# A change to a kernel

A Trainium2 kernel in Tile for eight cores. Each change is traced through the code before it is run; then its result is given, and at the end why.

## The inputs

From the reference program:

~~~python
D_MODEL = 1024
BATCH = 1
SEQ = 4096
DEPTH = 1
CHUNK = 64
MIX_WIDTH = D_MODEL
POOL_WIDTH = MIX_WIDTH // 2
ATTN_WIDTH = MIX_WIDTH - POOL_WIDTH
POOL_WINDOWS = (2, 4, 8, 16)
N_POOL_GROUPS = len(POOL_WINDOWS)
POOL_GROUP_DIM = POOL_WIDTH // N_POOL_GROUPS
HEAD_DIM = 64
N_HEADS = ATTN_WIDTH // HEAD_DIM
LEFT_CHUNKS = 8
BAND = (LEFT_CHUNKS + 1) * CHUNK
MAX_REL = 64
N_REL = 2 * MAX_REL + 1
IN_PROJ_WIDTH = 2 * POOL_WIDTH + 4 * ATTN_WIDTH
EPS = 1e-6
MASK_VALUE = -1e30
kernel_name = "hybrid_pool_chunkattn_block"
_drawn_inputs = setup_float32
def setup_float32(seed: int = 0) -> dict:
    key = jax.random.key(0)
    ks = jax.random.split(key, 9)
    x = jax.random.normal(ks[0], (BATCH, SEQ, D_MODEL), jnp.float32)
    norm_gain = 1.0 + 0.02 * jax.random.normal(ks[1], (DEPTH, D_MODEL), jnp.float32)
    w_in = jax.random.normal(ks[2], (DEPTH, D_MODEL, IN_PROJ_WIDTH), jnp.float32) * D_MODEL ** -0.5
    pool_w = jax.random.normal(ks[3], (DEPTH, N_POOL_GROUPS, POOL_GROUP_DIM, POOL_GROUP_DIM), jnp.float32) * POOL_GROUP_DIM ** -0.5
    pool_scale = 1.0 + 0.02 * jax.random.normal(ks[4], (DEPTH, POOL_WIDTH), jnp.float32)
    rel_bias = 0.5 * jax.random.normal(ks[5], (DEPTH, N_HEADS, N_REL), jnp.float32)
    w_out = jax.random.normal(ks[6], (DEPTH, MIX_WIDTH, D_MODEL), jnp.float32) * MIX_WIDTH ** -0.5
    final_norm_gain = 1.0 + 0.02 * jax.random.normal(ks[7], (D_MODEL,), jnp.float32)
    return {"x": x, "norm_gain": norm_gain, "w_in": w_in, "pool_w": pool_w,
            "pool_scale": pool_scale, "rel_bias": rel_bias, "w_out": w_out,
            "final_norm_gain": final_norm_gain}
def setup_float32(seed=0):
    import zlib
    import numpy as np
    out = dict(_drawn_inputs(seed))
    spreads = {}
    factors = {'norm_gain': 5.269, 'pool_scale': 8.0, 'rel_bias': 4.543, 'final_norm_gain': 2.862}
    for name, (base, spread) in spreads.items():
        noise = np.random.default_rng([zlib.crc32(name.encode()), seed]).standard_normal(out[name].shape)
        drawn = base * np.exp(spread * noise) if base else spread * noise
        out[name] = __import__('jax').numpy.asarray(drawn.astype(out[name].dtype))
    for name, factor in factors.items():
        out[name] = (out[name] * factor).astype(out[name].dtype)
    return out
def setup_inputs():
    return {k: jnp.asarray(v).astype(jnp.bfloat16) for k, v in setup_float32(0).items()}
~~~

## The kernel

This version passes the check below.

~~~python
from contextlib import ExitStack
import numpy as np
from concourse import bass, mybir
from concourse.libnrt import (
    PhysicalAddress,
    get_dma_mask_from_physical,
    logical_to_physical_core_id,
)
from concourse.masks import make_identity
BF = mybir.dt.bfloat16
F32 = mybir.dt.float32
ACTF = mybir.ActivationFunctionType
ALU = mybir.AluOpType
AX = mybir.AxisListType
ENG = mybir.EngineType
NEG = -1e30
def input_shard_spec():
    return {"x": (None, ("core_a", "core_b", "hbm"), None)}
def _peer(arm, r):
    lg = arm.logical - arm.logical % 8 + r
    phys = logical_to_physical_core_id(lg, arm.node_id_4)
    pa = PhysicalAddress.from_phys(phys, node_id=arm.node_id_4)
    return pa, get_dma_mask_from_physical(arm.pa.phys, phys)
def _engines(arm, src, dst):
    lg = arm.logical - arm.logical % 8
    a = logical_to_physical_core_id(lg + src, arm.node_id_4)
    b = logical_to_physical_core_id(lg + dst, arm.node_id_4)
    return bin(get_dma_mask_from_physical(a, b)).count("1")
def _tables():
    mask = np.zeros((8, 8, 2, 16), np.float32)
    for core in range(8):
        for c in range(8):
            loc = 8 + c
            for kc in range(16):
                ok = loc - 8 <= kc <= loc and (core > 0 or kc >= 8)
                far = kc <= loc - 2 - (c % 2)
                mask[core, c, 0, kc] = 0.0 if ok else NEG
                mask[core, c, 1, kc] = 1.0 if ok and far else 0.0
    onehot = np.zeros((8, 4, 8, 64), np.float32)
    for c in range(8):
        onehot[c, :, c] = 1.0
    onehot = onehot.astype(mybir.dt.np(BF)).reshape(8, 4, 512)
    cnt = np.zeros((8, 65), np.float32)
    for core in range(8):
        for g in range(4):
            w = 2 << g
            for t in range(16):
                cnt[core, g * 16 + t] = 1.0 / (min(w, t + 1) if core == 0 else w)
        cnt[core, 64] = 0.0 if core == 0 else 1.0
    return mask, onehot, cnt
def kernel(tc, ins, outs):
    nc = tc.nc
    x, w_in, w_out = ins["x"], ins["w_in"], ins["w_out"]
    out = outs[0]
    pid = nc.sync.partition_id()
    mask_np, onehot_np, cnt_np = _tables()
    mask_d = nc.inline_tensor(mask_np, name="mask_tab")
    onehot_d = nc.inline_tensor(onehot_np, name="onehot_tab")
    cnt_d = nc.inline_tensor(cnt_np, name="cnt_tab")
    e_d = nc.dram_tensor("bias_ext", [8, 320], BF)
    with (
        tc.sbuf_pool(name="const", bufs=1) as cp,
        tc.sbuf_pool(name="wts", bufs=3) as wp,
        tc.sbuf_pool(name="work", bufs=2) as sp,
        tc.psum_pool(name="ps", bufs=1) as pp,
        ExitStack() as ctx,
    ):
        ctx.enter_context(
            tc.manual_schedule(engines={ENG.PE, ENG.Activation, ENG.DVE, ENG.Pool, ENG.SP})
        )
        def ct(shape, dt, name):
            return cp.tile(shape, dt, name=name)
        xt = [ct([128, 1024], BF, f"xt{t}") for t in range(4)]
        gain = ct([128, 1024], BF, "gain")
        def load_x(t):
            nc.sync.dma_start(out=xt[t][:], in_=x[0, t * 128 : (t + 1) * 128, :])
        wsec = {}
        def load_w(name, c0, parts=1):
            w = wp.tile([128, 8, 512], BF, name=f"w_{name}", tag="w")
            src = w_in[0, :, c0 : c0 + 512].rearrange("(k p) c -> p k c", p=128)
            n = 8 // parts
            for i in range(parts):
                nc.sync.dma_start(out=w[:, i * n : (i + 1) * n, :], in_=src[:, i * n : (i + 1) * n, :])
            wsec[name] = w
        mk = ct([128, 2, 16], F32, "mk")
        cnt = ct([128, 65], F32, "cnt")
        b0 = ct([128, 8], BF, "b0")
        rb = ct([8, 129], BF, "rb")
        pw = ct([128, 4, 128], BF, "pw")
        psc = ct([128, 4], BF, "psc")
        wo = ct([128, 8, 1024], BF, "wo")
        gf = ct([128, 1024], BF, "gf")
        R = ct([128, 8, 192], BF, "R")
        Kh = ct([128, 2, 4, 512], BF, "Kh")
        Ko = ct([128, 2, 4, 512], BF, "Ko")
        Qz = ct([128, 2, 4, 512], BF, "Qz")
        Vh = ct([128, 4, 8, 65], BF, "Vh")
        Vo = ct([128, 4, 8, 65], BF, "Vo")
        pvx = ct([128, 4, 528], BF, "pvx")
        pvs = ct([128, 4, 16], BF, "pvs")
        pvh = ct([128, 4, 16], BF, "pvh")
        xT = ct([128, 8, 512], BF, "xT")
        yT = ct([128, 8, 512], BF, "yT")
        sg = ct([128, 8, 512], BF, "sg")
        rtile = [ct([128, 7, 1024], BF, f"recv{t}") for t in range(4)]
        halves = ((0, 64), (1, 0))
        load_x(0)
        nc.sync.dma_start(out=gain[:], in_=ins["norm_gain"][0].partition_broadcast(128))
        load_x(1)
        load_w("v", 2048, 2)
        load_x(2)
        load_x(3)
        for r0 in (0, 64):
            nc.sync.dma_start(out=mk[r0 : r0 + 8], in_=mask_d[bass.ds(pid, 1)].rearrange("a r m k -> (a r) m k"))
        nc.sync.dma_start(out=b0[:], in_=ins["rel_bias"][0, :, 0].partition_broadcast(128))
        load_w("k", 1536)
        nc.sync.dma_start(out=rb[:], in_=ins["rel_bias"][0])
        load_w("pv", 0)
        ident = ct([128, 128], BF, "ident")
        make_identity(nc, ident[:])
        mhalf = ct([128, 1], F32, "mhalf")
        nc.gpsimd.memset(mhalf[:], -0.5)
        for par, r0 in halves:
            nc.vector.memset(Kh[r0 : r0 + 64, par], 0.0)
        def rstd(ss):
            ms = sp.tile([128, 1], F32, name="ms", tag="ms", bufs=4)
            nc.gpsimd.tensor_scalar(
                out=ms[:], in0=ss, scalar1=1.0 / 1024, scalar2=1e-6, op0=ALU.mult, op1=ALU.add
            )
            rs = sp.tile([128, 1], F32, name="rs", tag="rs", bufs=4)
            nc.gpsimd.tensor_tensor(out=rs[:], in0=ms[:], in1=mhalf[:], op=ALU.pow)
            return rs
        xns = {}
        sss = {}
        def square(t):
            sq = sp.tile([128, 1024], BF, name="sq", tag="sq", bufs=1)
            ss = sp.tile([128, 1], F32, name="ss", tag="ss", bufs=4)
            nc.scalar.activation(out=sq[:], in_=xt[t][:], func=ACTF.Square, accum_out=ss[:])
            sss[t] = ss
        def normalize(t):
            rs = rstd(sss[t][:])
            xn = sp.tile([128, 1024], BF, name="xn", tag="xn", bufs=2)
            for c in (slice(0, 512), slice(512, 1024)):
                nc.vector.scalar_tensor_tensor(
                    out=xn[:, c], in0=xt[t][:, c], scalar=rs[:], in1=gain[:, c], op0=ALU.mult, op1=ALU.mult
                )
            xns[t] = xn
        def flip(t):
            for hf in range(2):
                tp = pp.tile([128, 4, 128], BF, name="tp", tag="S", bufs=2)
                for k in range(4):
                    kk = hf * 4 + k
                    nc.tensor.transpose(tp[:, k, :], xns[t][:, kk * 128 : (kk + 1) * 128], ident[:])
                nc.scalar.copy(xT[:, hf * 4 : hf * 4 + 4, t * 128 : (t + 1) * 128], tp[:])
        def values(t):
            ps = pp.tile([128, 512], F32, name="pj", tag="pj", bufs=2)
            for k in range(8):
                if k == 4 and t < 3:
                    flip(t + 1)
                nc.tensor.matmul(
                    ps[:], xT[:, k, t * 128 : (t + 1) * 128], wsec["v"][:, k, :],
                    start=(k == 0), stop=(k == 7),
                )
            nc.vector.tensor_copy(Vo[:, t, :, 0:64], ps[:].rearrange("p (h d) -> p h d", d=64))
        square(0)
        normalize(0)
        square(1)
        normalize(1)
        flip(0)
        square(2)
        normalize(2)
        square(3)
        values(0)
        normalize(3)
        for t in range(1, 4):
            values(t)
        nc.vector.memset(Vo[:, :, :, 64:65], 2.0)
        nc.sync.dma_start(out=cnt[:], in_=cnt_d[bass.ds(pid, 1), :].rearrange("a n -> (a n)").partition_broadcast(128))
        nc.sync.dma_start(out=pw[:], in_=ins["pool_w"][0].rearrange("g c d -> c g d"))
        nc.sync.dma_start(out=psc[:], in_=ins["pool_scale"][0].rearrange("(g d) -> d g", d=128))
        load_w("q", 1024)
        nc.sync.dma_start(out=wo[:], in_=w_out[0].rearrange("(k p) c -> p k c", p=128))
        nc.sync.dma_start(out=gf[:], in_=ins["final_norm_gain"][:].partition_broadcast(128))
        ext = ct([8, 320], BF, "ext")
        psh = ct([128, 4], F32, "psh")
        aux = ct([128, 4, 16], F32, "aux")
        def clear(buf):
            return [lambda par=par, r0=r0: nc.vector.memset(buf[r0 : r0 + 64, par], 0.0) for par, r0 in halves]
        def bias_rows():
            nc.vector.tensor_copy(ext[:, 0:127], rb[:, 0:1].to_broadcast([8, 127]))
            nc.vector.tensor_copy(ext[:, 127:256], rb[:])
            nc.vector.tensor_copy(ext[:, 256:320], rb[:, 128:129].to_broadcast([8, 64]))
            nc.vector.tensor_scalar(out=psh[:], in0=psc[:], scalar1=0.5, scalar2=None, op0=ALU.mult)
            for par, r0 in halves:
                a = slice(r0, r0 + 8)
                bb = b0[a, :].rearrange("p (j two) -> p j two", two=2)[:, :, par : par + 1].to_broadcast([8, 4, 16])
                nc.vector.tensor_tensor(
                    out=aux[a], in0=mk[a, 1:2, :].to_broadcast([8, 4, 16]), in1=bb, op=ALU.mult
                )
                nc.vector.tensor_tensor(
                    out=aux[a], in0=aux[a], in1=mk[a, 0:1, :].to_broadcast([8, 4, 16]), op=ALU.add
                )
        def spread(buf, k0, eng):
            def one(par, r0):
                a = slice(r0, r0 + 8)
                eng(
                    buf[a, par].rearrange("p j (c s) -> p j c s", s=64),
                    aux[a, :, k0 : k0 + 8].unsqueeze(3).to_broadcast([8, 4, 8, 64]),
                )
            return [lambda par=par, r0=r0: one(par, r0) for par, r0 in halves]
        def bias_tables():
            for par, r0 in halves:
                nc.sync.dma_start(out=Qz[r0 : r0 + 8, par], in_=onehot_d[:, :, :])
            nc.sync.dma_start(out=e_d[:, :], in_=ext[:])
            e_ap = e_d[:, :]
            nc.sync.dma_start(
                out=R[:], in_=bass.AP(e_ap.tensor, e_ap.offset, [[1, 128], [320, 8], [1, 192]])
            )
            load_w("ag", 2560)
        kh_rows = spread(Kh, 0, nc.vector.tensor_copy)
        ko_rows = spread(Ko, 8, nc.vector.tensor_copy)
        chores = clear(Ko) + clear(Qz)
        chores += [lambda: (bias_rows(), bias_tables(), ko_rows[0]()), ko_rows[1]] + kh_rows
        anti = ct([128, 128], BF, "anti")
        nc.gpsimd.memset(anti[:], 0.0)
        nc.gpsimd.affine_select(
            out=anti[:], in_=anti[:], compare_op=ALU.not_equal, fill=1.0,
            base=-127, pattern=[[1, 128]], channel_multiplier=1,
        )
        halo = [Vh[:], Kh[0:64, 0], Kh[64:128, 1], pvh[:]]
        with tc.collective(
            replica_groups=[list(range(8))],
            shared_outs=halo + [r[:] for r in rtile],
            sems=7,
        ) as cc:
            def send_next(moves, sem, wait):
                for arm in tc.SwitchCoreId([ENG.Pool], n=128):
                    me = arm.logical % 8
                    pa, m = _peer(arm, (me + 1) % 8)
                    kw = dict(remote_sem=sem, pid=pa.pnc, routing_id=pa.rid, dma_engine_mask=m)
                    for dst, src in moves:
                        cc.remote_dma(dst, src, **kw)
                    if wait:
                        n = _engines(arm, (me + 7) % 8, me)
                        cc.wait_inc(sem, wait[0] * n, acquire=wait[1])
            def proj(name, m, evac):
                box = []
                def part(i):
                    if i == 0:
                        box.append(pp.tile([128, 512], F32, name="pj", tag="pj", bufs=2))
                    ps = box[0]
                    for k in range(4 * i, 4 * i + 4):
                        nc.tensor.matmul(
                            ps[:], wsec[name][:, k, m * 128 : (m + 1) * 128], xT[:, k, :],
                            start=(k == 0), stop=(k == 7),
                        )
                    if i == 1:
                        evac(ps)
                return [lambda: part(0), lambda: part(1)]
            def run(parts):
                for p in parts:
                    p()
            def put_k(j):
                def f(ps):
                    nc.scalar.copy(Ko[0:64, 0, j, :], ps[0:64, :])
                    nc.vector.tensor_copy(Ko[64:128, 1, j, :], ps[64:128, :])
                return f
            send_next([(Vh[:], Vo[:])], cc.sems[4], None)
            for j in range(4):
                run(proj("k", j, put_k(j)))
                chores.pop(0)()
            def put_pv(g):
                def f(ps):
                    nc.scalar.copy(pvx[:, g, 16:528], ps[:])
                return f
            send_next(
                [(Kh[0:64, 0], Ko[0:64, 0]), (Kh[64:128, 1], Ko[64:128, 1])], cc.sems[4], (3, halo[0:3])
            )
            for g in range(4):
                run(proj("pv", g, put_pv(g)))
                if chores:
                    chores.pop(0)()
            nc.vector.tensor_copy(pvs[:], pvx[:, :, 512:528])
            send_next([(pvh[:], pvs[:])], cc.sems[5], (1, [pvh[:]]))
            load_w("pg", 512)
            def put_q(j):
                def f(ps):
                    nc.scalar.mul(Qz[0:64, 0, j, :], ps[0:64, :], 0.125)
                    nc.vector.tensor_scalar(
                        out=Qz[64:128, 1, j, :], in0=ps[64:128, :], scalar1=0.125, scalar2=None, op0=ALU.mult
                    )
                return f
            for j in range(3):
                run(proj("q", j, put_q(j)))
            now = [0]
            pre, post = {}, {}
            def later(d, n, f):
                d.setdefault(now[0] + n, []).append(f)
            def put_gate(slot):
                def f(ps):
                    th = sp.tile([128, 512], F32, name="th", tag="th")
                    def mul():
                        nc.vector.scalar_tensor_tensor(
                            out=sg[:, slot, :], in0=th[:], scalar=1.0, in1=ps[:], op0=ALU.add, op1=ALU.mult
                        )
                        if slot < 4:
                            nc.vector.tensor_tensor(
                                out=yT[:, slot, :], in0=yT[:, slot, :], in1=sg[:, slot, :], op=ALU.mult
                            )
                    later(pre, 1, lambda: nc.scalar.activation(out=th[:], in_=ps[:], func=ACTF.Tanh, scale=0.5))
                    later(post, 1, mul)
                return f
            def put_q_later(j):
                return lambda ps: later(pre, 1, lambda: put_q(j)(ps))
            tiles, probs, avs, flips = {}, {}, {}, {}
            def tok(t):
                return slice(t * 128, (t + 1) * 128)
            def scores(i):
                t, h = i // 8, i % 8
                j, par = h // 2, h % 2
                nh = 512 - 128 * t
                S = pp.tile([128, 2, 512], F32, name="S", tag="S", bufs=2)
                for bank, b_lo, b_hi in ((0, 0, 320), (1, 320, 640)):
                    for lo, hi, buf, off in ((0, nh, Kh, 128 * t), (nh, 640, Ko, -nh)):
                        s, e = max(lo, b_lo), min(hi, b_hi)
                        if s < e:
                            nc.tensor.matmul(
                                S[:, bank, s - b_lo : e - b_lo], Qz[:, par, j, tok(t)], buf[:, par, j, s + off : e + off],
                                start=(s == b_lo), stop=(bank == 0 and e == b_hi),
                            )
                nc.tensor.matmul(S[:, 1, 128:320], anti[:], R[:, h, :], start=False, stop=True)
                nm = sp.tile([128, 1], F32, name="nm", tag="nm", bufs=4)
                nc.vector.tensor_reduce(out=nm[:], in_=S[:, :, 0:320], axis=AX.XY, op=ALU.max, negate=True)
                tiles[i] = (S, nm)
            def expo(i):
                S, nm = tiles.pop(i)
                pb = sp.tile([128, 2, 320], BF, name="pb", tag="pb", bufs=3)
                nc.scalar.activation(out=pb[:], in_=S[:, :, 0:320], func=ACTF.Exp, bias=nm[:])
                probs[i] = pb
            def turn(i):
                pf = probs.pop(i)[:].rearrange("p a b -> p (a b)")
                pt = pp.tile([128, 7, 128], BF, name="pt", tag="pt")
                for kk in range(5):
                    nc.tensor.transpose(pt[:, kk, :], pf[:, kk * 128 : (kk + 1) * 128], ident[:])
                pts = sp.tile([128, 5, 128], BF, name="pts", tag="pts", bufs=3)
                if i % 4 != 3:
                    nc.scalar.copy(pts[:], pt[:, 0:5, :])
                else:
                    nc.vector.tensor_copy(pts[:], pt[:, 0:5, :])
                flips[i] = pts
                settle(pt)
            def apply(i):
                t, h = i // 8, i % 8
                half, hh = h // 4, h % 4
                if hh == 0:
                    avs[0] = pp.tile([128, 4, 65], F32, name="av", tag="av")
                av, pts = avs[0], flips.pop(i)
                for kk in range(5):
                    V = Vh[:, t + kk, h, :] if t + kk < 4 else Vo[:, t + kk - 4, h, :]
                    nc.tensor.matmul(av[:, hh, :], pts[:, kk, :], V, start=(kk == 0), stop=(kk == 4))
                if hh == 3:
                    rec = sp.tile([128, 4], F32, name="rec", tag="rec", bufs=2)
                    nc.vector.reciprocal(rec[:], av[:, :, 64])
                    y = sp.tile([128, 4, 64], BF, name="y", tag="y")
                    nc.vector.tensor_tensor(
                        out=y[:], in0=av[:, :, 0:64], in1=rec[:].unsqueeze(2).to_broadcast([128, 4, 64]), op=ALU.mult
                    )
                    avs["y"] = (t, half, y)
            def settle(pt):
                if "y" not in avs:
                    return
                t, half, y = avs.pop("y")
                yp = pt[:, 5:7, :]
                for q in range(2):
                    nc.tensor.transpose(
                        yp[:, q, :], y[:, 2 * q : 2 * q + 2, :].rearrange("p a b -> p (a b)"), ident[:]
                    )
                r = slice(4 + 2 * half, 6 + 2 * half)
                if t == 0:
                    nc.vector.tensor_copy(yT[:, r, tok(t)], yp)
                else:
                    nc.vector.tensor_tensor(out=yT[:, r, tok(t)], in0=yp, in1=sg[:, r, tok(t)], op=ALU.mult)
            def gate_first():
                nc.vector.tensor_tensor(
                    out=yT[:, 4:8, tok(0)], in0=yT[:, 4:8, tok(0)], in1=sg[:, 4:8, tok(0)], op=ALU.mult
                )
            wins = []
            def pool_sums():
                nc.gpsimd.tensor_scalar(
                    out=pvx[:, :, 0:16], in0=pvh[:], scalar1=cnt[:, 64:65], scalar2=None, op0=ALU.mult
                )
                for g in range(4):
                    cur, n0 = pvx[:, g, :], 0
                    for step in range(g + 1):
                        sh = 1 << step
                        if step == g:
                            nxt = sp.tile([128, 528], BF, name="win", tag="win", bufs=4)
                        else:
                            nxt = sp.tile([128, 528], F32, name=f"s{step % 2}", tag=f"s{step % 2}", bufs=1)
                        nc.gpsimd.tensor_tensor(
                            out=nxt[:, n0 + sh : 528], in0=cur[:, n0 + sh : 528], in1=cur[:, n0 : 528 - sh], op=ALU.add
                        )
                        cur, n0 = nxt[:], n0 + sh
                    wins.append(cur)
            def pool_diff(g):
                cur = wins[g]
                fx = sp.tile([128, 16], F32, name="fx", tag="fx")
                nc.vector.tensor_tensor(
                    out=fx[:], in0=cur[:, 16:32], in1=cnt[:, g * 16 : g * 16 + 16], op=ALU.mult
                )
                nc.vector.scalar_tensor_tensor(
                    out=cur[:, 32:528], in0=cur[:, 32:528], scalar=1.0 / (2 << g), in1=pvx[:, g, 32:528],
                    op0=ALU.mult, op1=ALU.subtract,
                )
                nc.vector.tensor_tensor(
                    out=cur[:, 16:32], in0=fx[:], in1=pvx[:, g, 16:32], op=ALU.subtract
                )
            def pool_mix(g):
                ps = pp.tile([128, 512], F32, name="pj", tag="pj", bufs=2)
                nc.tensor.matmul(ps[:], pw[:, g, :], wins[g][:, 16:528], start=True, stop=True)
                later(post, 0, lambda: nc.vector.tensor_scalar(
                    out=yT[:, g, :], in0=ps[:], scalar1=psh[:, g : g + 1], scalar2=None, op0=ALU.mult
                ))
            def outproj(t):
                last = t == 3
                box = {}
                def mm(n, ks, first, final):
                    if first:
                        if n == 0:
                            box["xr"] = sp.tile([128, 1024], F32, name="xr", tag="xr", bufs=1)
                            box["ss"] = sp.tile([128, 2], F32, name="ss2", tag="ss2", bufs=2)
                        box[n] = pp.tile([128, 512], F32, name="pj", tag="pj", bufs=2)
                    for k in ks:
                        nc.tensor.matmul(
                            box[n][:], yT[:, k, tok(t)], wo[:, k, n * 512 : (n + 1) * 512],
                            start=(first and k == ks[0]), stop=(final and k == ks[-1]),
                        )
                def add(n):
                    c = slice(n * 512, (n + 1) * 512)
                    xr = box["xr"]
                    nc.vector.tensor_tensor(out=xr[:, c], in0=box[n][:], in1=xt[t][:, c], op=ALU.add)
                def residual(n):
                    nc.tensor.matmul(
                        box[n][:], ident[:], xt[t][:, n * 512 : (n + 1) * 512], start=False, stop=False
                    )
                def src(n):
                    return box[n][:] if last else box["xr"][:, n * 512 : (n + 1) * 512]
                def sumsq(n):
                    c = slice(n * 512, (n + 1) * 512)
                    sq = sp.tile([128, 1024], BF, name="sq", tag="sq", bufs=1)
                    nc.scalar.activation(
                        out=sq[:, c], in_=src(n), func=ACTF.Square, scale=1.0 / 32,
                        accum_out=box["ss"][:, n : n + 1],
                    )
                def gains(n):
                    c = slice(n * 512, (n + 1) * 512)
                    eng = nc.vector if last else nc.gpsimd
                    eng.tensor_tensor(out=box["xr"][:, c], in0=src(n), in1=gf[:, c], op=ALU.mult)
                def finish():
                    xr, ss = box["xr"], box["ss"]
                    ms = sp.tile([128, 1], F32, name="ms", tag="ms", bufs=4)
                    nc.gpsimd.tensor_scalar(
                        out=ms[:], in0=ss[:, 0:1], scalar1=ss[:, 1:2], scalar2=1e-6, op0=ALU.add, op1=ALU.add
                    )
                    rs = sp.tile([128, 1], F32, name="rs", tag="rs", bufs=4)
                    nc.gpsimd.tensor_tensor(out=rs[:], in0=ms[:], in1=mhalf[:], op=ALU.pow)
                    ot = sp.tile([128, 1024], BF, name="ot", tag="xn", bufs=2)
                    rows = out[0].rearrange("(r t p) d -> t p r d", t=4, p=128)[t]
                    cuts = ((0, 512, t), (512, 1024, 6)) if last else ((0, 1024, t),)
                    for c0, c1, _ in cuts:
                        nc.vector.tensor_scalar(
                            out=ot[:, c0:c1], in0=xr[:, c0:c1], scalar1=rs[:], scalar2=None, op0=ALU.mult
                        )
                    for c0, c1, sem in cuts:
                        for arm in tc.SwitchCoreId([ENG.Pool, ENG.SP], n=128):
                            me = arm.logical % 8
                            if me != 0:
                                pa, m = _peer(arm, 0)
                                cc.remote_dma(
                                    rtile[t][:, me - 1, c0:c1], ot[:, c0:c1], remote_sem=cc.sems[sem],
                                    pid=pa.pnc, routing_id=pa.rid, dma_engine_mask=m,
                                )
                            else:
                                nc.sync.dma_start(out=rows[:, 0, c0:c1], in_=ot[:, c0:c1])
                                n = sum(_engines(arm, r, 0) for r in range(1, 8))
                                cc.wait_inc(cc.sems[sem], n, acquire=[rtile[t][:, :, c0:c1]])
                                nc.sync.dma_start(out=rows[:, 1:, c0:c1], in_=rtile[t][:, :, c0:c1])
                return mm, add, residual, sumsq, gains, finish
            def out_parts(t):
                mm, add, residual, sumsq, gains, finish = outproj(t)
                lo, hi = range(0, 4), range(4, 8)
                def end(n):
                    mm(n, lo, False, True)
                    later(pre, 1, lambda: add(n))
                    later(post, 1, lambda: sumsq(n))
                    later(pre, 2, lambda: gains(n))
                    if n == 1:
                        later(post, 2, finish)
                return [
                    lambda: mm(0, hi, True, False), lambda: end(0), lambda: mm(1, hi, True, False), lambda: end(1)
                ]
            pool_sums()
            fill = []
            for j in range(3, 4):
                fill += proj("q", j, put_q_later(j))
            for j in range(4):
                fill += proj("ag", j, put_gate(4 + j))
            for j in range(4):
                fill += proj("pg", j, put_gate(j))
            for t in range(3):
                fill += out_parts(t)
            for g in range(4):
                pre.setdefault(10 + 2 * g, []).append(lambda g=g: pool_diff(g))
            post.setdefault(11, []).append(gate_first)
            mm, add, residual, sumsq, gains, finish = outproj(3)
            for n in range(2):
                fill.append(lambda n=n: (mm(n, range(0, 4), True, False), residual(n)))
            assert len(fill) == 32
            def todo(d, i):
                for f in d.pop(i, []):
                    f()
            for i in range(32):
                now[0] = i
                todo(pre, i)
                scores(i)
                if i > 0:
                    turn(i - 1)
                expo(i)
                if 11 <= i < 19 and i % 2:
                    pool_mix((i - 11) // 2)
                fill[i]()
                if i > 0:
                    apply(i - 1)
                todo(post, i)
            turn(31)
            mm(0, range(4, 6), False, False)
            mm(1, range(4, 6), False, False)
            apply(31)
            settle(pp.tile([128, 7, 128], BF, name="pt", tag="pt"))
            for n in range(2):
                mm(n, range(6, 8), False, True)
                sumsq(n)
                gains(n)
            finish()
            assert not pre and not post
~~~

## The check

Each version is built for the chip and then run in the instruction-level simulator with its race detector on. The run must end, and the outputs must be finite and agree with the reference within bounds. A version can fail by a data race, a semaphore race, a deadlock, NaN or inf, wrong values, a read of memory that it has not written, or a refusal by the build. The simulator fills memory that was never written with NaN and refuses most reads of bytes that still belong to an earlier tile. Tile gives a tile its slot at its first write; tiles of one tag take their slots in the order in which the code first writes them, while other ready work may be reordered; a deadlock over slots is found when the kernel is built.

## Change 1, to the kernel above

~~~diff
--- before.py
+++ after.py
@@ -45,7 +45,7 @@
         for g in range(4):
             w = 2 << g
             for t in range(16):
-                cnt[core, g * 16 + t] = 1.0 / (min(w, t + 1) if core == 0 else w)
+                cnt[core, g * 16 + t] = w / min(w, t + 1) if core == 0 else 1.0
         cnt[core, 64] = 0.0 if core == 0 else 1.0
     return mask, onehot, cnt
 def kernel(tc, ins, outs):
@@ -190,7 +190,10 @@
             nc.vector.tensor_copy(ext[:, 0:127], rb[:, 0:1].to_broadcast([8, 127]))
             nc.vector.tensor_copy(ext[:, 127:256], rb[:])
             nc.vector.tensor_copy(ext[:, 256:320], rb[:, 128:129].to_broadcast([8, 64]))
-            nc.vector.tensor_scalar(out=psh[:], in0=psc[:], scalar1=0.5, scalar2=None, op0=ALU.mult)
+            for g in range(4):
+                nc.vector.tensor_scalar(
+                    out=psh[:, g : g + 1], in0=psc[:, g : g + 1], scalar1=0.5 / (2 << g), scalar2=None, op0=ALU.mult
+                )
             for par, r0 in halves:
                 a = slice(r0, r0 + 8)
                 bb = b0[a, :].rearrange("p (j two) -> p j two", two=2)[:, :, par : par + 1].to_broadcast([8, 4, 16])
@@ -290,7 +293,7 @@
                         out=Qz[64:128, 1, j, :], in0=ps[64:128, :], scalar1=0.125, scalar2=None, op0=ALU.mult
                     )
                 return f
-            for j in range(3):
+            for j in range(2):
                 run(proj("q", j, put_q(j)))
             now = [0]
             pre, post = {}, {}
@@ -342,13 +345,15 @@
                 pt = pp.tile([128, 7, 128], BF, name="pt", tag="pt")
                 for kk in range(5):
                     nc.tensor.transpose(pt[:, kk, :], pf[:, kk * 128 : (kk + 1) * 128], ident[:])
+                put = settle(pt) if i % 4 == 1 else None
                 pts = sp.tile([128, 5, 128], BF, name="pts", tag="pts", bufs=3)
                 if i % 4 != 3:
                     nc.scalar.copy(pts[:], pt[:, 0:5, :])
                 else:
                     nc.vector.tensor_copy(pts[:], pt[:, 0:5, :])
                 flips[i] = pts
-                settle(pt)
+                if put:
+                    put()
             def apply(i):
                 t, h = i // 8, i % 8
                 half, hh = h // 4, h % 4
@@ -368,7 +373,7 @@
                     avs["y"] = (t, half, y)
             def settle(pt):
                 if "y" not in avs:
-                    return
+                    return None
                 t, half, y = avs.pop("y")
                 yp = pt[:, 5:7, :]
                 for q in range(2):
@@ -377,9 +382,10 @@
                     )
                 r = slice(4 + 2 * half, 6 + 2 * half)
                 if t == 0:
-                    nc.vector.tensor_copy(yT[:, r, tok(t)], yp)
-                else:
-                    nc.vector.tensor_tensor(out=yT[:, r, tok(t)], in0=yp, in1=sg[:, r, tok(t)], op=ALU.mult)
+                    return lambda: nc.vector.tensor_copy(yT[:, r, tok(t)], yp)
+                return lambda: nc.vector.tensor_tensor(
+                    out=yT[:, r, tok(t)], in0=yp, in1=sg[:, r, tok(t)], op=ALU.mult
+                )
             def gate_first():
                 nc.vector.tensor_tensor(
                     out=yT[:, 4:8, tok(0)], in0=yT[:, 4:8, tok(0)], in1=sg[:, 4:8, tok(0)], op=ALU.mult
@@ -393,31 +399,26 @@
                     cur, n0 = pvx[:, g, :], 0
                     for step in range(g + 1):
                         sh = 1 << step
-                        if step == g:
-                            nxt = sp.tile([128, 528], BF, name="win", tag="win", bufs=4)
-                        else:
-                            nxt = sp.tile([128, 528], F32, name=f"s{step % 2}", tag=f"s{step % 2}", bufs=1)
+                        nxt = sp.tile([128, 528], F32, name=f"s{step % 2}", tag=f"s{step % 2}", bufs=1)
                         nc.gpsimd.tensor_tensor(
                             out=nxt[:, n0 + sh : 528], in0=cur[:, n0 + sh : 528], in1=cur[:, n0 : 528 - sh], op=ALU.add
                         )
                         cur, n0 = nxt[:], n0 + sh
-                    wins.append(cur)
-            def pool_diff(g):
-                cur = wins[g]
-                fx = sp.tile([128, 16], F32, name="fx", tag="fx")
-                nc.vector.tensor_tensor(
-                    out=fx[:], in0=cur[:, 16:32], in1=cnt[:, g * 16 : g * 16 + 16], op=ALU.mult
-                )
-                nc.vector.scalar_tensor_tensor(
-                    out=cur[:, 32:528], in0=cur[:, 32:528], scalar=1.0 / (2 << g), in1=pvx[:, g, 32:528],
-                    op0=ALU.mult, op1=ALU.subtract,
-                )
-                nc.vector.tensor_tensor(
-                    out=cur[:, 16:32], in0=fx[:], in1=pvx[:, g, 16:32], op=ALU.subtract
-                )
+                    nc.gpsimd.tensor_tensor(
+                        out=cur[:, 16:32], in0=cur[:, 16:32], in1=cnt[:, g * 16 : g * 16 + 16], op=ALU.mult
+                    )
+                    own = sp.tile([128, 528], F32, name="own", tag=f"s{1 - g % 2}", bufs=1)
+                    nc.gpsimd.tensor_scalar(
+                        out=own[:, 16:528], in0=pvx[:, g, 16:528], scalar1=float(2 << g), scalar2=None, op0=ALU.mult
+                    )
+                    d = sp.tile([128, 512], BF, name="d", tag="d", bufs=4)
+                    nc.gpsimd.tensor_tensor(
+                        out=d[:], in0=cur[:, 16:528], in1=own[:, 16:528], op=ALU.subtract
+                    )
+                    wins.append(d)
             def pool_mix(g):
                 ps = pp.tile([128, 512], F32, name="pj", tag="pj", bufs=2)
-                nc.tensor.matmul(ps[:], pw[:, g, :], wins[g][:, 16:528], start=True, stop=True)
+                nc.tensor.matmul(ps[:], pw[:, g, :], wins[g][:], start=True, stop=True)
                 later(post, 0, lambda: nc.vector.tensor_scalar(
                     out=yT[:, g, :], in0=ps[:], scalar1=psh[:, g : g + 1], scalar2=None, op0=ALU.mult
                 ))
@@ -454,16 +455,19 @@
                     )
                 def gains(n):
                     c = slice(n * 512, (n + 1) * 512)
-                    eng = nc.vector if last else nc.gpsimd
+                    eng = nc.vector if t > 1 else nc.gpsimd
                     eng.tensor_tensor(out=box["xr"][:, c], in0=src(n), in1=gf[:, c], op=ALU.mult)
-                def finish():
-                    xr, ss = box["xr"], box["ss"]
+                def scale():
+                    ss = box["ss"]
                     ms = sp.tile([128, 1], F32, name="ms", tag="ms", bufs=4)
                     nc.gpsimd.tensor_scalar(
                         out=ms[:], in0=ss[:, 0:1], scalar1=ss[:, 1:2], scalar2=1e-6, op0=ALU.add, op1=ALU.add
                     )
                     rs = sp.tile([128, 1], F32, name="rs", tag="rs", bufs=4)
                     nc.gpsimd.tensor_tensor(out=rs[:], in0=ms[:], in1=mhalf[:], op=ALU.pow)
+                    box["rs"] = rs
+                def finish():
+                    xr, rs = box["xr"], box["rs"]
                     ot = sp.tile([128, 1024], BF, name="ot", tag="xn", bufs=2)
                     rows = out[0].rearrange("(r t p) d -> t p r d", t=4, p=128)[t]
                     cuts = ((0, 512, t), (512, 1024, 6)) if last else ((0, 1024, t),)
@@ -485,9 +489,9 @@
                                 n = sum(_engines(arm, r, 0) for r in range(1, 8))
                                 cc.wait_inc(cc.sems[sem], n, acquire=[rtile[t][:, :, c0:c1]])
                                 nc.sync.dma_start(out=rows[:, 1:, c0:c1], in_=rtile[t][:, :, c0:c1])
-                return mm, add, residual, sumsq, gains, finish
+                return mm, add, residual, sumsq, gains, scale, finish
             def out_parts(t):
-                mm, add, residual, sumsq, gains, finish = outproj(t)
+                mm, add, residual, sumsq, gains, scale, finish = outproj(t)
                 lo, hi = range(0, 4), range(4, 8)
                 def end(n):
                     mm(n, lo, False, True)
@@ -495,7 +499,8 @@
                     later(post, 1, lambda: sumsq(n))
                     later(pre, 2, lambda: gains(n))
                     if n == 1:
-                        later(post, 2, finish)
+                        later(pre, 2, scale)
+                        later(post, 3 if t < 2 else 2, finish)
                 return [
                     lambda: mm(0, hi, True, False), lambda: end(0), lambda: mm(1, hi, True, False), lambda: end(1)
                 ]
@@ -509,23 +514,24 @@
                 fill += proj("pg", j, put_gate(j))
             for t in range(3):
                 fill += out_parts(t)
-            for g in range(4):
-                pre.setdefault(10 + 2 * g, []).append(lambda g=g: pool_diff(g))
             post.setdefault(11, []).append(gate_first)
-            mm, add, residual, sumsq, gains, finish = outproj(3)
+            mm, add, residual, sumsq, gains, scale, finish = outproj(3)
             for n in range(2):
                 fill.append(lambda n=n: (mm(n, range(0, 4), True, False), residual(n)))
             assert len(fill) == 32
             def todo(d, i):
                 for f in d.pop(i, []):
                     f()
+            scores(0)
+            expo(0)
+            run(proj("q", 2, put_q(2)))
             for i in range(32):
                 now[0] = i
                 todo(pre, i)
-                scores(i)
                 if i > 0:
+                    scores(i)
                     turn(i - 1)
-                expo(i)
+                    expo(i)
                 if 11 <= i < 19 and i % 2:
                     pool_mix((i - 11) // 2)
                 fill[i]()
@@ -536,10 +542,11 @@
             mm(0, range(4, 6), False, False)
             mm(1, range(4, 6), False, False)
             apply(31)
-            settle(pp.tile([128, 7, 128], BF, name="pt", tag="pt"))
+            settle(pp.tile([128, 7, 128], BF, name="pt", tag="pt"))()
             for n in range(2):
                 mm(n, range(6, 8), False, True)
                 sumsq(n)
                 gains(n)
+            scale()
             finish()
             assert not pre and not post
~~~

### Trace

1. The diff, in order:
 - `cnt` table entries become `w / min(w, t+1)` on core 0, else 1.0.
 - `psh` is built column by column with `0.5 / (2 << g)`.
 - The `q` projection loop before the main loop shrinks to j = 0, 1.
 - `turn`/`settle`: settle runs only at `i % 4 == 1`, its transposes go before the `pts` copy, and it returns a closure (PSUM tag `pt`, `yT`).
 - `pool_sums` now does the whole pooling on GpSimd (tags `s0`, `s1`, `d`); `pool_diff` and tags `win`, `fx` go.
 - `pool_mix` reads `wins[g][:]`.
 - `gains` uses VectorE for t > 1.
 - `finish` splits into `scale` and `finish`; for t < 2 `finish` moves to `post` + 3.
 - `scores(0)`, `expo(0)` and the j = 2 projection precede the loop; the tail calls the settle closure and `scale()`.

2. Pool arithmetic. Old result: window sum / count − own, times 0.5 scale. New: `cur[:, 16:32]` is multiplied by w/min, then `d = cur - w*own`, and `psh` carries 0.5/w. On core 0 with g = 3, t = 0: 16·sum − 16·own, times 0.5/16, equals 0.5(sum − own). On other cores the factor is 1.0. The values agree.

3. Do the `s0`/`s1` rings with one slot each hold? For g = 0, `nxt` is s0 and `own` is s1. For g = 1: s0, s1, then `own` in s0, whose tile was last read by step 1. For g = 3: s0, s1, s0, s1, then `own` in s0, last read by step 3. Every old tile has its last reader earlier on GpSimd, so each new first write can get its slot. Written ranges: at g = 3 `n0` ends at 15, so 16:528 is written; `own` is written on 16:528 only and read there. `d` has four slots for four tiles. All operands are SBUF, as GpSimd requires. Space: four `win` slots of 1056 bytes become four `d` slots of 1024, and `fx` leaves, so nothing grows.

4. `pool_mix` reads `d` with shape [128, 512] into a one-bank `pj`. It runs at trips 11, 13, 15 and 17, and the `yT` scaling is in `post` of the same trip. The gate for slot 0 multiplies at `post` 12, after `post` 11. This closes.

5. Delayed settle. `apply(3)` at trip 4 leaves `y`; `turn(5)` at trip 6 consumes it. `apply(7)` at trip 8 is settled by `turn(9)` at trip 10, before `gate_first` at `post` 11. For t = 2, half 1: `apply(23)` at trip 24, `turn(25)` at trip 26, ahead of `fill[26]` in that trip, which reads `yT` rows 4:8. For t = 3, half 0: `apply(27)` at trip 28, `turn(29)` at trip 30, before the tail's k = 4, 5. The last `y` comes from `apply(31)` and the tail settles it. At `turn(1)` there is no `y`, so `put` is None. No `y` is overwritten in `avs`.

6. Does moving the settle transposes ahead of the copy cause a `PSUM_COLLISION`? The Trainium skill's PSUM page says two engines on one bank and quadrant at once raise that error. All accesses are to the one tile `pt`, and Tile serializes same-bank pairs of two engines, so the ScalarE copy follows the transposes and VectorE's `put()` follows in turn.

7. Early `scores(0)`: it reads `Qz[:, 0, 0, tok(0)]`, whose partitions 0:64 are written by `put_q(0)`; the j = 2 rows are first needed by `scores(4)`. The j = 3 projection is in `fill[0]`, `fill[1]`, its evacuation at `pre` 2, and its need at `scores(6)`. This is in order.

8. Output phase schedule. `fill` holds 2 + 8 + 8 = 18 entries, so `out_parts(0)` has 18 to 21, `out_parts(1)` has 22 to 25, `out_parts(2)` has 26 to 29, and 30, 31 are the last. For t = 0, `end(1)` is at 21: `add(1)` at `pre` 22, `sumsq(1)` at `post` 22, `gains(1)` then `scale` at `pre` 23. Both `ss` columns are written before `scale`. `finish` is at 21 + 3 = `post` 24. For t = 1 it is `post` 28; for t = 2 it is `post` 31. The closing assert over `pre` and `post` holds.

9. Does the later `finish` keep `xr` too long? The line is `box["xr"] = sp.tile([128, 1024], F32, name="xr", tag="xr", bufs=1)`, and no hunk alters it. For t = 1, `fill[22]` creates the tile object and `fill[23]` is `end(0)`, so `later(pre, 1, lambda: add(0))` lands at `pre` 24. `add(0)` is `nc.vector.tensor_tensor(out=xr[:, c], ...)`, the first write to the t = 1 `xr`.

10. At trip 24, `todo(pre, i)` comes first and `todo(post, i)` last. So VectorE's program has `add(0)` of t = 1 before the `nc.vector.tensor_scalar(out=ot[:, c0:c1], in0=xr[:, c0:c1], ...)` of t = 0's `finish`. The single slot is released only after that read. The new tile's first write waits for the release, and the read stands behind that write on the same engine.

11. Could another order rescue it? `tc.manual_schedule` names PE, Activation, DVE, Pool and SP, so VectorE keeps the code's order. Before the change, `finish` of t = 0 was at `post` 23, one stage ahead of `pre` 24. The same cycle recurs for t = 1: `finish` at `post` 28 against `add(0)` of t = 2 at `pre` 28 (`end(0)` at 27).

12. Other places in the phase: `rs` has four slots, enough for the longer hold, and `ss2` two. For t = 2, `finish` at `post` 31 precedes the tail's `gains(0)`, the first write of t = 3's `xr`, so that pair is in order.

13. Weighing: pool arithmetic, settle timing and early scores hold up. The `xr` slot cycle on VectorE occurs on every core and every run, and slot deadlocks are found at build time. The forecast is a deadlock on tag `xr` between t = 0's `finish` and t = 1's `add(0)`.

Verdict before the run: it deadlocks (chance of passing: 6 in 100).

### Result

The version deadlocked.

~~~text
concourse.bass_interp.DeadlockException: Deadlock detected!
Tile xr_1946 (needed by I-1991, InstTensorTensor from kernel.py::442) is waiting for a slot of tag 'xr' (without tag= or offset=, a tile's tag is its name) of pool 'work' (bufs=1); all of that tag's slots are held by xr_1823.
If the tiles on a line above must be live at the same time, raise bufs= for their tag or give some of them another tag.
Core 0, ins I-1998, InstTensorReduce from kernel.py::336 deadlocked waiting for instruction I-1991, InstTensorTensor from kernel.py::442 to start in instruction I-1998
Core 0, ins I-2006, InstTensorCopy from kernel.py::353 deadlocked waiting for instruction I-1998, InstTensorReduce from kernel.py::336 to start in instruction I-2006
Core 0, ins I-2008, InstActivation from kernel.py::341 deadlocked waiting for instruction I-1998, InstTensorReduce from kernel.py::336 to complete in instruction I-2008
Core 0, ins I-2014, InstMatmult from kernel.py::365 deadlocked waiting for instruction I-2006, InstTensorCopy from kernel.py::353 to complete in instruction I-2014
Core 0, ins I-2015, InstMatmult from kernel.py::365 deadlocked waiting for instruction I-2006, InstTensorCopy from kernel.py::353 to complete in instruction I-2015
Core 0, ins I-2015, InstMatmult from kernel.py::365 deadlocked waiting for instruction I-2014, InstMatmult from kernel.py::365 to start in instruction I-2015
Core 0, ins I-2016, InstMatmult from kernel.py::365 deadlocked waiting for instruction I-2015, InstMatmult from kernel.py::365 to start in instruction I-2016
Core 0, ins I-2017, InstMatmult from kernel.py::365 deadlocked waiting for 
~~~

## Trying a fix

Steps 9 to 11 found this: `xr_1946` is t = 1's `xr`, first written by I-1991 in `add(0)`, and `xr_1823` is t = 0's, read by `finish`. A repair must put `finish` before `add(0)` on VectorE, for t = 0 and t = 1, without another slot.

~~~diff
--- before.py
+++ after.py
@@ -501,5 +501,5 @@
                     if n == 1:
                         later(pre, 2, scale)
-                        later(post, 3 if t < 2 else 2, finish)
+                        later(pre if t < 2 else post, 3 if t < 2 else 2, finish)
                 return [
                     lambda: mm(0, hi, True, False), lambda: end(0), lambda: mm(1, hi, True, False), lambda: end(1)
~~~

`finish` joins the `pre` lists of trips 24 and 28 at trips 21 and 25; `add(0)` joins them at 23 and 27, so the last `xr` read comes first. `scale` is already in `pre` 23 and 27. No tile grows. The new risk is the earlier switch on Pool and SP, but its inputs are all issued before it. A fault in the pooling or settle hunks hidden so far remains possible, though the traced orders close. Chance of passing: 91 in 100.

The patched version passed the check.

The run confirms that the ordering cures the deadlock, for the check; the patched version was not run on a chip. It tests no hunk alone. The one line covers t = 0 and t = 1; no other place needs mending. Given up is `finish`'s wait from `pre` to `post` of its trip. The plan's "must put `finish` before `add(0)`" and "without another slot" are too strong: a second `xr` slot also breaks the cycle, if 4096 more bytes per partition fit.

## Why change 1 failed

The rule is Tile's slot rule: a new tile's first write waits until the slot's earlier tile has had its last use. Under `tc.manual_schedule` that use must not stand behind the write on one engine. Before the change `finish` was in `post` 2, at trips 23 and 27, ahead of the next `add(0)` at `pre` 24 and 28.

On a chip. The build stops while the instructions are being ordered, so no program exists and nothing reaches a chip.

The trace in hindsight. The forecast of a deadlock was right. Steps 9 and 10 decided it, by setting `add(0)` at `pre` 24 against `finish` at `post` 24 on one VectorE queue with one slot. Step 11 holds too: the written order stands, and the earlier position at `post` 23 kept the pair in order.

The repeat that step 11 names for t = 1 at trip 28 was not shown by the failing run, whose message names the first cycle. The patched version moves both reads and passes.

To carry over. When a change delays the last use of a tile, find the first write of the later tile that takes its slot: the next tile where the tag has one slot. Where the engines keep the written order, the use must not stand behind that write, neither on one engine nor through waits between engines.
